# A change to a kernel

A Trainium2 kernel in raw Bass. Each change is traced through the code before it is run; then its result is given, and at the end why.

## The inputs

From the reference program:

~~~python
D_MODEL = 2048
BATCH = 1
SEQ = 512
DEPTH = 1
CHUNK = 64
MEM_LEN = 256
H_A = 16
HKV_A = 2
G_A = H_A // HKV_A
HD_A = 64
WINDOW = 128
W_CH = WINDOW // CHUNK
H_B = 16
HD_B = 64
QBLK = 128
H_C = 4
HD_C = 256
NUM_BUCKETS = 32
MAX_DISTANCE = 128
A_Q = H_A * HD_A
A_KV = HKV_A * HD_A
B_W = H_B * HD_B
C_W = H_C * HD_C
N_BRANCH = 3
BRANCH_W = 1024
LN_EPS = 1e-5
SPLIT_SIZES = (A_Q, A_KV, A_KV, A_Q,
               B_W, B_W, B_W, H_B, B_W,
               C_W, C_W,
               N_BRANCH * D_MODEL)
N_IN = sum(SPLIT_SIZES)
kernel_name = "hybrid_swa_sink_fox_memxattn_deepnorm"
_drawn_inputs = setup_inputs
def setup_inputs(seed: int = 0) -> dict:
    key = jax.random.key(seed)
    ks = jax.random.split(key, 16)
    beta = (8.0 * DEPTH) ** -0.25
    f32 = jnp.float32
    x = jax.random.normal(ks[0], (BATCH, SEQ, D_MODEL), f32)
    mem = jax.random.normal(ks[1], (BATCH, MEM_LEN, D_MODEL), f32)
    ln_in_g = 1.0 + 0.02 * jax.random.normal(ks[2], (D_MODEL,), f32)
    ln_in_b = 0.02 * jax.random.normal(ks[3], (D_MODEL,), f32)
    rel_table = 0.5 * jax.random.normal(ks[4], (NUM_BUCKETS, H_A), f32)
    col_scale = jnp.concatenate([
        jnp.ones((A_Q + A_KV,), f32), jnp.full((A_KV,), beta, f32), jnp.ones((A_Q + 2 * B_W,), f32),
        jnp.full((B_W,), beta, f32), jnp.ones((H_B + B_W + 2 * C_W + N_BRANCH * D_MODEL,), f32)])
    w_in = jax.random.normal(ks[5], (DEPTH, D_MODEL, N_IN), f32) * (D_MODEL ** -0.5) * col_scale
    b_gate = 0.02 * jax.random.normal(ks[6], (DEPTH, N_BRANCH, D_MODEL), f32)
    b_forget = jnp.linspace(1.0, 6.0, H_B, dtype=f32)[None, :] + 0.1 * jax.random.normal(ks[7], (DEPTH, H_B), f32)
    sinks = 0.5 * jax.random.normal(ks[8], (DEPTH, H_A), f32)
    mkv_scale = jnp.concatenate([jnp.ones((C_W,), f32), jnp.full((C_W,), beta, f32)])
    w_mem_kv = jax.random.normal(ks[9], (DEPTH, D_MODEL, 2 * C_W), f32) * (D_MODEL ** -0.5) * mkv_scale
    w_branch = jax.random.normal(ks[10], (DEPTH, N_BRANCH, BRANCH_W, D_MODEL), f32) * (BRANCH_W ** -0.5) * beta
    w_out = jax.random.normal(ks[11], (DEPTH, D_MODEL, D_MODEL), f32) * (D_MODEL ** -0.5) * beta
    ln_g = 1.0 + 0.02 * jax.random.normal(ks[12], (DEPTH, D_MODEL), f32)
    ln_b = 0.02 * jax.random.normal(ks[13], (DEPTH, D_MODEL), f32)
    return {"x": x, "mem": mem, "ln_in_g": ln_in_g, "ln_in_b": ln_in_b, "rel_table": rel_table,
            "w_in": w_in, "b_gate": b_gate, "b_forget": b_forget, "sinks": sinks,
            "w_mem_kv": w_mem_kv, "w_branch": w_branch, "w_out": w_out, "ln_g": ln_g, "ln_b": ln_b}
def setup_inputs(seed=0):
    import zlib
    import numpy as np
    out = dict(_drawn_inputs(seed))
    spreads = {}
    factors = {'mem': 8.0,
     'ln_in_g': 2.772,
     'ln_in_b': 2.939,
     'rel_table': 8.0,
     'b_gate': 8.0,
     'b_forget': 147.072,
     'sinks': 200.0,
     'w_mem_kv': 8.0,
     'ln_g': 24.551,
     'ln_b': 23.453}
    for name, (base, spread) in spreads.items():
        noise = np.random.default_rng([zlib.crc32(name.encode()), seed]).standard_normal(out[name].shape)
        drawn = base * np.exp(spread * noise) if base else spread * noise
        out[name] = __import__('jax').numpy.asarray(drawn.astype(out[name].dtype))
    for name, factor in factors.items():
        out[name] = (out[name] * factor).astype(out[name].dtype)
    return out
~~~

## The kernel

This version passes the check below. Parts that the changes do not touch are left out, as marked.

~~~python
from contextlib import ExitStack
import concourse.bass as bass
from concourse import mybir
F32 = mybir.dt.float32
F32R = mybir.dt.float32r
BF16 = mybir.dt.bfloat16
ALU = mybir.AluOpType
ACT = mybir.ActivationFunctionType
AX = mybir.AxisListType
P = 128
D = 2048
SEQ = 512
MEM = 256
TT = SEQ // P
MT = MEM // P
KT = D // P
BW = 1024
BT = BW // P
HEADS = 16
PAIRS = HEADS // 2
HC = 4
# ... lines 22 to 28 left out
BQ, BK, BV, BF, BG = 2304, 3328, 4352, 5376, 5392
CQ, CG, MG = 6416, 7440, 8464
# ... lines 31 to 34 left out
OB = 512
# ... lines 36 to 52 left out
JOB_MC = JOB_C + 4 * HC
JOB_F = JOB_MC + 2 * KT
JOB_B = JOB_F + 1
# ... lines 56 to 60 left out
FILL_C = FILL_K + 6 * HC
FILL_B = FILL_C + 2 * HC
FILL_KV = FILL_B + 8 * PAIRS
FILL_A = FILL_KV + 2
class Steps:
    def __init__(self, eng, sem, per, i=0):
        self.eng, self.sem, self.per, self.i, self.n = eng, sem, per, i, 0
    def mark(self, ins):
        ins.then_inc(self.sem, 1)
        self.n += 1
    def settle(self):
        self.eng.wait_ge(self.sem, self.i * self.per + self.n)
    def close(self):
        assert self.n == self.per, (self.sem, self.n, self.per)
def q_off(qb):
    return P * (qb * (qb + 1) // 2)
def k_off(kb):
    return P * sum(TT - k for k in range(kb))
def program(nc, x, mem, ln_in_g, ln_in_b, rel_table, w_in, b_gate, b_forget, sinks,
            w_mem_kv, w_branch, w_out, ln_g, ln_b, bucket_onehot, out):
    ds = bass.ds
    x_t = x[0].rearrange("(t p) d -> t p d", p=P)
    out_t = out[0].rearrange("(t p) d -> t p d", p=P)
# ... lines 84 to 90 stand in the diff
    H_HI, H_LO, RAW, W_HI, W_LO, BR_HI, BR_LO = 0, 32768, 65536, 81920, 98304, 114688, 131072
    R1 = 147456
    CONST = R1 + 32768
    R2 = CONST + 3072
    h_hi = at(H_HI, "h_hi", [P, KT, SEQ], F32R)
    h_lo = at(H_LO, "h_lo", [P, KT, SEQ], F32R)
# ... lines 97 to 99 left out
    br_hi = at(BR_HI, "branch_hi", [P, BT, SEQ], F32R)
    br_lo = at(BR_LO, "branch_lo", [P, BT, SEQ], F32R)
# ... lines 102 to 128 left out
    table = at(R2 + 22528, "rel_table_sb", [32, HEADS], F32)
    onehot = at(R2 + 22592, "onehot_sb", [32, TOEP], F32)
    toep_sb = at(R2 + 23872, "toeplitz_sb", [HEADS, TOEP], F32)
    bg_rows = at(R2 + 25152, "b_gate_rows", [N_BRANCH * KT, P], F32)
    c_q = at(R1, "c_q", [P, 2, SEQ], F32)
    c_sg = at(R1 + 4096, "c_silu", [P, 2, SEQ], F32)
    c_e = at(R1 + 8192, "c_tanh", [P, 2, SEQ], F32)
    c_f = at(R1 + 12288, "c_gated", [P, 2, SEQ], F32)
    c_p = at(R1 + 16384, "c_probs", [P, TT, MEM], F32)
# ... lines 138 to 156 stand in the diff
    a_vh = at(R2 + 8192, "a_v_half", [P, TT - 1, P], F32)
    a_vt = at(R2 + 9728, "a_v_transposed", [P, SEQ], F32)
    a_sg = at(R2 + 11776, "a_silu", [P, SEQ], F32)
    a_e = at(R2 + 13824, "a_tanh", [P, SEQ], F32)
    a_bias = at(R2 + 15872, "a_bias", [P, 2, WIN], F32)
    a_p = at(R2 + 17408, "a_probs", [P, TT, 2, WIN], F32)
    a_pta = at(R2 + 9728, "a_probs_before_t", [64, TT, 2, 64], F32)
    a_ptb = at(R2 + 23552, "a_probs_own_t", [P, TT, 2, P], F32)
    resid = at(BR_HI, "resid", [P, TT, D], F32)
# ... lines 166 to 168 left out
    with ExitStack() as ctx:
        def bank(name):
            return ctx.enter_context(nc.psum_tensor(name, [P, 512], F32))
        def sem(name):
            return ctx.enter_context(nc.semaphore(name))
        acc = [bank(f"acc{b}") for b in range(2)]
        sc = [bank(f"scores{b}") for b in range(3)]
        tp = [bank(f"transposed{b}") for b in range(2)]
        ob = bank("attended")
# ... lines 178 to 186 left out
        acc_free = [sem(f"acc_free{b}") for b in range(2)]
        filled = sem("fills_transposed")
        copied = sem("fills_copied")
# ... lines 190 to 220 left out
        v_turned = sem("v_turned")
        v_ready = sem("v_ready")
# ... lines 223 to 226 left out
        c_o = sem("c_attended")
        b_hi_ready = sem("b_queries_keys_hi_ready")
        b_scores = sem("b_scores_ready")
        b_negmax = sem("b_negmax_ready")
# ... lines 231 to 236 stand in the diff
        a_probs = sem("a_probs_ready")
        a_o = sem("a_attended")
        a_biased = sem("a_bias_used")
        bias_loaded = sem("a_bias_loaded")
        tanh_ready = sem("tanh_ready")
        silu_ready = sem("silu_ready")
        gated = sem("branch_gated")
        br_hi_ready = sem("branch_hi_ready")
        branch_ready = sem("branch_ready")
        gate_ready = sem("gate_tanh_ready")
        merged_added = sem("merged_added")
        f_logit = sem("forget_logit_ready")
        f_exp = sem("forget_exp_ready")
        f_log = sem("forget_log_ready")
# ... lines 251 to 257 stand in the diff
        m_hi_ready = sem("merged_hi_ready")
        m_ready = sem("merged_split")
        resid_loaded = sem("resid_loaded")
        rows2_loaded = sem("ln_rows2_loaded")
# ... lines 262 to 272 left out
        def _(sp):
# ... lines 274 to 284 left out
            def load_k(n):
                i, s = n // 8, n % 8
                col = (BW if s < 4 else 0) + (2 * i + (s % 4) // 2) * P
# ... lines 288 to 303 left out
            with sp.Fori(0, HC) as i:
                for s in range(8):
                    col = (CQ if s < 4 else CG) + ((s % 4) // 2) * P
                    load(CH_C + s + 8 * i, (CH_C + s) % RING, tile(w_in[0], s % 2, col + 2 * P * i), CK)
            def merge(ch, branch):
                with sp.Fori(0, KT // 4) as i:
                    for s in range(12):
                        col = (s // 3) * P + 4 * P * i
# ... lines 312 to 317 left out
            with sp.Fori(0, PAIRS) as i:
                for s in range(8):
                    col = (BK, BQ, BV, BG)[s // 2]
# ... lines 321 to 345 left out
        def _(pe):
# ... lines 347 to 364 left out
            def fill(f, i, per, tiles, done=None):
# ... lines 366 to 369 left out
                last.then_inc(filled, 1)
            pe.wait_ge(ident_made, 2)
            for f in range(FILL_K):
                if f % 2 == 0:
                    pe.wait_ge(mem_loaded[f // 2], 16)
                if f >= 4:
                    pe.wait_ge(copied, f - 3)
                for kk in range(2):
                    for t in range(MT):
                        col = kk * MEM + t * P
# ... lines 380 to 382 left out
                last.then_inc(filled, 1)
# ... lines 384 to 389 left out
            pe.wait_ge(copied, FILL_K)
# ... lines 391 to 409 left out
            pe.wait_ge(copied, FILL_C)
            with pe.Fori(0, HC) as i:
# ... lines 412 to 426 left out
                def c_values_stage():
                    pe.wait_ge(copied, FILL_C + 2 + 2 * i)
# ... lines 429 to 437 left out
            def merge(ch, job, branches_done, first_hooks=None):
                def merge_pass(i, hooks):
                    for u in range(4):
# ... lines 441 to 443 left out
                        if u == 0:
                            pe.wait_ge(branch_ready, branches_done)
# ... lines 446 to 450 left out
            merge(CH_MC, JOB_MC, BT)
            for s in range(2):
                chunk(CH_F + s, 0, 0, JOB_F, 0, s, 2, h_hi, h_lo, SEQ)
            pe.wait_ge(made, 1)
            with pe.Fori(0, PAIRS) as i:
                def b_scores_stage(hh):
# ... lines 457 to 476 stand in the diff
                def b_turn_stage(hh, key_blocks):
                    pe.wait_ge(b_probs, hh + 1 + 2 * i)
                    for kb in key_blocks:
                        fill(FILL_B + 4 * hh + kb, i, 8,
                             [((qb - kb) * P, b_p[:, q_off(qb) + kb * P:q_off(qb) + (kb + 1) * P])
                              for qb in range(kb, TT)])
                def b_turn_v():
                    pe.wait_ge(vt_ready, 1 + i)
                    for t in range(TT):
                        last = pe.transpose(ob[:, t * P:(t + 1) * P], b_e[:, t * P:(t + 1) * P], ident[:, :])
                    last.then_inc(v_turned, 1)
                def b_values_stage(hh):
# ... lines 489 to 501 stand in the diff
                             7: lambda: b_values_stage(0)},
                         7: {2: lambda: b_turn_stage(1, (0, 1)), 4: lambda: b_turn_stage(1, (2, 3)),
                             7: lambda: b_values_stage(1)}}
                for s in range(8):
                    chunk(CH_B + s, 8, i, JOB_B + s // 2, 4, s % 2, 2, h_hi, h_lo, SEQ, hooks.get(s))
            merge(CH_MB, JOB_MB, 2 * BT)
# ... lines 508 to 516 left out
            def a_scores_stage(i, g):
                pe.wait_ge(k_ready, PAIRS + 1)
                pe.wait_ge(q_ready, 2 * HC + PAIRS + 1 + i)
                pe.wait_ge(gated, 2 * BT + i)
                for t in range(TT):
                    skip = 64 if t == 0 else 0
                    for hh in range(2):
                        half = slice(hh * 64, hh * 64 + 64)
# ... lines 525 to 538 left out
            def a_values_stage(i, g):
                kv = slice(g * 64, g * 64 + 64)
                pe.wait_ge(copied, FILL_A + 4 * i)
                for hh in range(2):
                    for t in range(TT):
                        rows = slice(hh * 64, hh * 64 + 64)
# ... lines 545 to 604 left out
        def _(act):
# ... lines 606 to 624 left out
            for i in range(HC):
# ... lines 626 to 632 left out
                def mv_part(m):
# ... lines 634 to 637 left out
                    act.activation(mv_t[:, m, :], acc[j % 2][:, 0:MEM], ACT.Copy).then_inc(mvt_ready, 1)
                    act.wait_ge(mvt_ready, 2 * i + m + 1)
                    act.sem_inc(acc_free[j % 2], 1)
                def mk_part(m):
                    job_done(c0 + 5 + 2 * m)
                    j = JOB_K + 4 * i + 2 + m
                    act.activation(mk_all[:, 2 * i + m, :], acc[j % 2][:, 0:MEM], ACT.Copy)\
                        .then_inc(acc_free[j % 2], 1)
# ... lines 646 to 660 left out
            def tanh_half(j, dst):
                act.activation(dst, acc[j % 2][:, :], ACT.Tanh, scale=0.5).then_inc(tanh_ready, 1)
            with act.Fori(0, HC) as i:
                for s in range(8):
                    if s in (2, 4):
                        m = s // 2 - 1
                        job_done(CH_C + 2 * m + 1, 8, i)
                        act.activation(c_q[:, m, :], acc[(JOB_C + m) % 2][:, :], ACT.Copy,
                                       scale=1.0 / 16).then_inc(q_ready, 1)
                        act.wait_ge(q_ready, m + 1 + 2 * i)
                        act.sem_inc(acc_free[(JOB_C + m) % 2], 1)
# ... lines 672 to 684 left out
                for d in range(2):
                    act.wait_ge(gated, d + 1 + 2 * i)
                    act.activation(br_hi[:, ds(2 * i + d, 1), :], c_f[:, d:d + 1, :], ACT.Copy)\
                        .then_inc(br_hi_ready, 1)
            def merge(ch, job, branch, first_hooks=None):
                def merge_pass(i, hooks):
                    for s in range(12):
# ... lines 692 to 694 left out
                        if s % 3 == 2:
# ... lines 696 to 700 left out
                            act.sem_inc(acc_free[(job + 2 * u) % 2], 1)
# ... lines 702 to 710 left out
            act.activation(f_n[:, :], f_n[:, :], ACT.Exp).then_inc(f_exp, 1)
            act.wait_ge(f_exp, 1)
            act.activation(f_n[:, :], f_n[:, :], ACT.Ln, bias=1.0).then_inc(f_log, 1)
            with act.Fori(0, PAIRS) as i:
                def b_exps(hh):
                    for n, (b, parts) in enumerate(((1, ((1, 0),)), (0, ((0, 0), (2, P))), (2, ((3, 0),)))):
                        act.wait_ge(b_negmax, 3 * hh + n + 1 + 6 * i)
                        for qb, col in parts:
                            w = (qb + 1) * P
                            last = act.activation(b_p[:, q_off(qb):q_off(qb) + w], sc[b][:, col:col + w],
# ... lines 721 to 750 stand in the diff
                    job_done(CH_KV + 1)
                    act.activation(a_vt[:, :], acc[JOB_KV % 2][:, :], ACT.Copy).then_inc(vt_ready, 1)
                    act.wait_ge(vt_ready, PAIRS + 1)
                    act.sem_inc(acc_free[JOB_KV % 2], 1)
                split_hi(CH_KV + s)
            def a_branch_hi(i):
                act.wait_ge(gated, 2 * BT + i)
                act.activation(br_hi[:, ds(i - 1, 1), :], a_e[:, :].unsqueeze(1), ACT.Copy)\
                    .then_inc(br_hi_ready, 1)
            def a_pass(i, first):
                for s in range(4):
                    if s == 2:
# ... lines 763 to 766 left out
                        act.sem_inc(acc_free[JOB_A % 2], 1)
# ... lines 768 to 783 left out
                act.wait_ge(branch_ready, 2 * BT + i)
# ... lines 785 to 789 left out
            def merged_hi(k):
                act.wait_ge(merged_added, KT + k + 1)
                act.activation(h_hi[:, k, :], merged[:, k, :], ACT.Copy).then_inc(m_hi_ready, 1)
# ... lines 793 to 799 left out
            for t in range(TT):
                act.wait_ge(var2_ready, t + 1)
                act.activation(small[:, 4, t:t + 1], mv[:, t, 0:1], ACT.Copy, scale=-1.0).then_inc(ln_act, 1)
                act.wait_ge(ln_act, 2 * t + 1)
                act.wait_ge(rstd2_ready, t + 1)
                act.activation(small[:, 5, t:t + 1], small[:, 4, t:t + 1], ACT.Identity,
                               scale=small[:, 3, t:t + 1]).then_inc(ln_act, 1)
                act.wait_ge(ln_act, 2 * t + 2)
                z = resid[:, t, DVE_COLS:D]
                act.activation(z, z, ACT.Identity, bias=small[:, 5, t:t + 1],
                               scale=small[:, 3, t:t + 1]).then_inc(norm_done, 1)
        @block.vector
        def _(dve):
            def split_lo(c, per=0, i=0):
# ... lines 814 to 818 left out
                dve.tensor_tensor(w_lo[:, slot, :], raw[:, slot, :], w_hi[:, slot, :].bitcast(F32),
                                  ALU.subtract).then_inc(lo_ready, 1)
# ... lines 821 to 825 left out
            dve.memset(window_mask[:, :], 0.0).then_inc(acc_free[0], 1)
            dve.memset(neg_max[:, :], 0.0).then_inc(acc_free[1], 1)
            dve.memset(row_inv[:, :], 0.0).then_inc(out_free, 3)
            dve.wait_ge(acc_free[0], 1)
            dve.memset(window_mask[0:64, P:WIN], NEG).then_inc(zeroed, 1)
            dve.memset(window_mask[64:P, 0:64], NEG).then_inc(zeroed, 1)
            for f in range(FILL_K):
                dve.wait_ge(mem_hi_ready, f + 1)
                dve.tensor_tensor(mem_lo[:, 2 * f:2 * f + 2, :],
                                  mem_banks[f % 4][:, :].rearrange("p (k m) -> p k m", k=2),
                                  mem_hi[:, 2 * f:2 * f + 2, :].bitcast(F32), ALU.subtract)\
                    .then_inc(copied, 1)
# ... lines 838 to 866 left out
            for i in range(HC):
                c0 = CH_K + 8 * i
                def mv_part(m):
                    f = FILL_K + 6 * i + m
                    dve.wait_ge(filled, f + 1)
                    col = (2 * i + m) * P
# ... lines 873 to 877 left out
                def h_part(q):
                    f = FILL_K + 6 * i + 2 + q
                    dve.wait_ge(h_hi_ready, 4 * i + q + 1)
                    part = (slice(None), slice(4 * q, 4 * q + 4), slice(i * P, (i + 1) * P))
# ... lines 882 to 904 left out
            def silu(j, jper, i, e, dst, count, steps):
# ... lines 906 to 908 left out
                dve.tensor_tensor(dst, acc[j % 2][:, :], e, ALU.mult).then_inc(acc_free[j % 2], 1)
            def silu_done(j, jper, i):
                dve.wait_ge(acc_free[j % 2], j // 2 + 2 + i * (jper // 2))
            with dve.Fori(0, HC) as i:
                steps = Steps(dve, dve_c, 3, i)
                for s in range(8):
# ... lines 915 to 920 left out
                    if s == 6:
                        silu(JOB_C + 2, 4, i, c_e[:, 0, :], c_sg[:, 0, :], 1 + 2 * i, steps)
                        for kb in range(MT):
                            dve.wait_ge(filled, FILL_C + kb + 1 + 2 * i)
                            dve.tensor_copy(c_pt[:, kb, :], tp[(FILL_C + kb) % 2][:, :]).then_inc(copied, 1)
# ... lines 926 to 937 left out
                for d in range(2):
                    dve.wait_ge(c_o, d + 1 + 2 * i)
                    dve.tensor_tensor(c_f[:, d, :], (ob, sc[2])[d][:, :], c_sg[:, d, :], ALU.mult)\
                        .then_inc(gated, 1)
                for d in range(2):
                    dve.wait_ge(br_hi_ready, d + 1 + 2 * i)
                    dve.tensor_tensor(br_lo[:, ds(2 * i + d, 1), :], c_f[:, d:d + 1, :],
                                      br_hi[:, ds(2 * i + d, 1), :].bitcast(F32), ALU.subtract)\
                        .then_inc(branch_ready, 1)
                steps.close()
            def merge(ch, job, branch, first_hooks=None):
                first = (1 - branch) * KT
                if branch == 1:
                    for b in range(2):
                        dve.wait_ge(acc_free[b], (JOB_F + 1 - b) // 2 + 1)
                def merge_pass(i, hooks):
# ... lines 954 to 959 left out
                    def add_term(u):
# ... lines 961 to 963 left out
                        if branch == 2:
                            dve.tensor_tensor(tile, acc[b][:, :].unsqueeze(1),
                                              gate[u % 2][:, :].unsqueeze(1), ALU.mult)\
                                .then_inc(acc_free[b], 1)
                        else:
# ... lines 969 to 971 left out
                            dve.sem_inc(acc_free[b], 1)
                            dve.tensor_tensor(tile, tile, term[:, :].unsqueeze(1), ALU.add)\
                                .then_inc(merged_added, 1)
                            dve.wait_ge(merged_added, first + u + 1 + 4 * i)
# ... lines 976 to 984 left out
                    steps.close()
                if first_hooks:
                    merge_pass(0, first_hooks)
# ... lines 988 to 996 stand in the diff
            job_done(CH_F + 1)
            dve.wait_ge(small_loaded, 32)
            dve.tensor_scalar(f_z[:, :], acc[JOB_F % 2][0:HEADS, :], bf_col[:, 0:1], None, ALU.add)\
                .then_inc(acc_free[JOB_F % 2], 1)
            dve.wait_ge(acc_free[JOB_F % 2], JOB_F // 2 + 2)
            dve.scalar_tensor_tensor(out=f_n[:, :], in0=f_z[:, :], scalar=-1.0, in1=f_z[:, :],
                                     op0=ALU.mult, op1=ALU.min).then_inc(f_logit, 1)
            dve.wait_ge(f_log, 1)
            steps.mark(dve.scalar_tensor_tensor(out=f_z[:, :], in0=f_z[:, :], scalar=0.0, in1=f_n[:, :],
                                                op0=ALU.min, op1=ALU.subtract))
            steps.settle()
            steps.mark(dve.tensor_tensor_scan(f_n[:, :], f_z[:, :], f_zero[:, :], 0.0, ALU.add, ALU.add))
# ... lines 1009 to 1019 stand in the diff
            dve.sem_inc(f_ready, 1)
            steps.close()
            with dve.Fori(0, PAIRS) as i:
                steps = Steps(dve, dve_b, 3, i)
                def b_max(hh):
                    for n, (b, parts) in enumerate(((1, ((1, 0),)), (0, ((0, 0), (2, P))), (2, ((3, 0),)))):
                        dve.wait_ge(b_scores, 3 * hh + n + 1 + 6 * i)
                        for qb, col in parts:
                            last = dve.tensor_reduce(neg_max[:, 4 * hh + qb:4 * hh + qb + 1],
                                                     sc[b][:, col:col + (qb + 1) * P], AX.X, ALU.max,
                                                     negate=True)
                        last.then_inc(b_negmax, 1)
                def b_normalise(hh):
                    dve.wait_ge(b_exp, 4 * hh + 4 + 8 * i)
                    steps.mark(dve.reciprocal(row_inv[:, 4 * hh:4 * hh + 4], row_sum[:, 4 * hh:4 * hh + 4]))
                    steps.settle()
                    for qb in range(TT):
                        p = b_p[:, q_off(qb):q_off(qb + 1)]
# ... lines 1038 to 1094 stand in the diff
                    dve.wait_ge(filled, FILL_KV + 1)
                    dve.tensor_copy(a_v[:, :, :], tp[FILL_KV % 2][:, :].rearrange("p (t d) -> p t d", t=TT))\
                        .then_inc(copied, 1)
                    dve.wait_ge(filled, FILL_KV + 2)
                    dve.tensor_copy(a_vh[:, :, :], tp[(FILL_KV + 1) % 2][:, 0:(TT - 1) * P]
                                    .rearrange("p (t d) -> p t d", t=TT - 1)).then_inc(copied, 1)
                split_lo(CH_KV + s)
            job_done(CH_KV + 3)
            steps = Steps(dve, dve_kv, 4)
# ... lines 1104 to 1108 left out
            dve.sem_inc(acc_free[(JOB_KV + 1) % 2], 1)
# ... lines 1110 to 1112 left out
            def a_copies(i, tiles):
                for t in tiles:
                    f = FILL_A + t - 4
                    dve.wait_ge(filled, f + 1 + 4 * i)
# ... lines 1117 to 1119 left out
                    dve.tensor_copy(a_ptb[:, t, :, :], turned[:, :, 1, :]).then_inc(copied, 1)
            def a_gate(i):
                dve.wait_ge(a_o, i)
                dve.tensor_tensor(a_e[:, :], ob[:, :], a_sg[:, :], ALU.mult).then_inc(gated, 1)
            def a_branch_lo(i):
                dve.wait_ge(br_hi_ready, 2 * BT + i)
                dve.tensor_tensor(br_lo[:, ds(i - 1, 1), :], a_e[:, :].unsqueeze(1),
                                  br_hi[:, ds(i - 1, 1), :].bitcast(F32), ALU.subtract)\
                    .then_inc(branch_ready, 1)
# ... lines 1129 to 1161 left out
            def a_normalise(i, steps):
                for tp2 in range(2):
                    rng = slice(4 * tp2, 4 * tp2 + 4)
# ... lines 1165 to 1169 left out
                    for t in (2 * tp2, 2 * tp2 + 1):
                        first = 64 if t == 0 else 0
# ... lines 1172 to 1236 left out
            for i in range(D // (2 * OB)):
                c0 = CH_OUT + OUT_CH * i
                col = 2 * OB * i
# ... lines 1240 to 1267 left out
        def _(pool):
# ... lines 1269 to 1288 left out
            for t in range(TT):
# ... lines 1290 to 1298 left out
                pool.tensor_tensor(x_part, x_part, g_row[:, 0:POOL_COLS], ALU.mult).then_inc(pool_step, 1)
                pool.wait_ge(pool_step, 5 + 2 * t + 2)
                pool.tensor_tensor(x_part, x_part, b_row[:, 0:POOL_COLS], ALU.add).then_inc(h_ready, 1)
# ... lines 1302 to 1304 left out
                if t >= 1 and t + 1 < TT:
                    pool.wait_ge(h_stored[(t - 1) % 2], 16 * ((t - 1) // 2 + 1))
                    pool.wait_ge(filled, FILL_K + 6 * t)
# ... lines 1308 to 1311 left out
            pool.dma_start(toep.ap(), toep_sb[:, :].unsqueeze(1).broadcast_to((HEADS, P, TOEP)))\
                .then_inc(toep_stored, 16)
            pool.wait_ge(copied, FILL_C)
            pool.wait_ge(acc_free[0], JOB_C // 2 + 1)
            pool.wait_ge(acc_free[1], JOB_C // 2 + 1)
            pool.dma_start(mk_head[:, :, :], mk_all[:, 0:2, :]).then_inc(head_loaded[0], 16)
            pool.dma_start(mv_head[:, :, :], mv_all[:, :, 0:256]).then_inc(head_loaded[1], 16)
            with pool.Fori(1, HC) as i:
                pool.wait_ge(c_o, 2 * i)
# ... lines 1321 to 1337 stand in the diff
                src = toep.ap()[h].rearrange("h q l -> h (q l)")
                src = src[:, P - 1:P - 1 + P * (TOEP - 1)].rearrange("h (q l) -> q h l", l=TOEP - 1)
                pool.dma_start(a_bias[:, :, :], src[:, :, 0:WIN]).then_inc(bias_loaded, 16)
            bias(slice(0, 2))
            with pool.Fori(1, PAIRS) as i:
                pool.wait_ge(a_biased, i)
                bias(ds(2 * i, 2))
            for k in range(4):
                pool.wait_ge(m_hi_ready, k + 1)
                pool.tensor_tensor(h_lo[:, k, :], merged[:, k, :], h_hi[:, k, :].bitcast(F32),
                                   ALU.subtract).then_inc(m_ready, 1)
            pool.wait_ge(multiplied, CH_OUT)
            pool.wait_ge(branch_ready, 3 * BT)
# ... lines 1351 to 1354 left out
            for t in range(TT):
# ... lines 1356 to 1363 left out
                pool.tensor_tensor(z, z, g2_row[:, DVE_COLS:D], ALU.mult).then_inc(pool_step, 1)
                pool.wait_ge(pool_step, 5 + 2 * TT + 2 * t + 2)
                pool.tensor_tensor(z, z, b2_row[:, DVE_COLS:D], ALU.add).then_inc(pool_out, 1)
# ... lines 1367 to 1381 left out
def kernel(**inputs):
# ... lines 1383 to 1387 left out
    for name in _INS + ["bucket_onehot"]:
        a = np.ascontiguousarray(_bucket_onehot() if name == "bucket_onehot" else inputs[name])
        arrays[f"in_{name}"] = a
        args.append(nc.dram_tensor(f"in_{name}", a.shape, mybir.dt.from_np(a.dtype),
                                   kind="ExternalInput").ap())
# ... lines 1393 to 1396 left out
~~~

## The check

Each version is built for the chip and then run in the instruction-level simulator with its race detector on. The run must end, and the outputs must be finite and agree with the reference within bounds. A version can fail by a data race, a semaphore race, a deadlock, NaN or inf, wrong values, a read of memory that it has not written, or a refusal by the build. The simulator fills memory that was never written with NaN and refuses most reads of bytes that still belong to an earlier tile.

## Change 1, to the kernel above

~~~diff
--- before.py
+++ after.py
@@ -84,7 +84,7 @@
     mem_t = mem[0].rearrange("(t p) d -> p t d", p=P)
     h_dram = nc.dram_tensor("h_scratch", (TT, P, D), F32, kind="Internal").ap()
     toep = nc.dram_tensor("toeplitz_scratch", (HEADS, P, TOEP), F32, kind="Internal")
-    cum_dram = nc.dram_tensor("cumlog_scratch", (HEADS, 3, SEQ), BF16, kind="Internal").ap()
+    cum_dram = nc.dram_tensor("cumlog_scratch", (HEADS, 3, SEQ), F32R, kind="Internal").ap()
     base = -(-nc.sbuf_base // 64) * 64
     def at(offset, name, shape, dtype):
         return nc.alloc_sbuf_tensor_at(name, shape, dtype, offset=base + offset)
@@ -138,19 +138,22 @@
     c_pt = at(R1 + 20480, "c_probs_t", [P, MT, SEQ], F32)
     gate = [at(R2 + 2048 * b, f"gate{b}", [P, SEQ], F32) for b in range(2)]
     term = at(R2 + 4096, "term", [P, SEQ], F32)
-    b_qs = at(R2, "b_q_hi_lo", [P, 2, SEQ], F32R)
-    b_ks = at(R2 + 4096, "b_k_hi_hi", [P, 2, SEQ], F32R)
-    b_klo = at(R2 + 8192, "b_k_lo", [P, SEQ], F32R)
-    b_e = at(R2 + 10240, "b_tanh", [P, SEQ], F32)
-    b_v = at(R2 + 12288, "b_v", [P, TT, P], F32)
-    b_p = at(R2 + 14336, "b_probs", [P, q_off(TT)], F32)
-    b_pt = at(R2 + 19456, "b_probs_t", [P, k_off(TT)], F32)
-    q_rows = at(R2 + 24576, "cum_query_rows", [6, 2, SEQ], BF16)
-    k_rows = at(R2 + 26624, "cum_key_rows", [6, 2, SEQ], BF16)
-    f_z = at(R2 + 12288, "forget_logit", [HEADS, SEQ], F32)
-    f_n = at(R2 + 14336, "forget_tmp", [HEADS, SEQ], F32)
-    f_zero = at(R2 + 16384, "forget_zero", [HEADS, SEQ], F32)
-    f_parts = at(R2 + 18432, "cum_parts", [HEADS, 3, SEQ], BF16)
+    b_q1 = at(R2, "b_q_hi_rows", [P, 2, SEQ], F32R)
+    b_k1 = at(R2 + 4096, "b_k_hi_rows", [P, 2, SEQ], F32R)
+    b_q2 = at(R2 + 8192, "b_q_hi_lo", [P, 2, SEQ], F32R)
+    b_k2 = at(R2 + 12288, "b_k_lo_hi", [P, 2, SEQ], F32R)
+    b_p = at(R2 + 16384, "b_probs", [P, q_off(TT)], F32)
+    b_pth = at(R2 + 21504, "b_probs_t_hi", [P, k_off(TT)], F32R)
+    b_e = at(R2 + 26624, "b_tanh", [P, SEQ], F32)
+    b_ptl = at(BR_HI, "b_probs_t_lo", [P, k_off(TT)], F32R)
+    b_v = at(BR_HI + 5120, "b_v_hi_lo", [P, TT, 2, 2, 64], F32R)
+    b_sum = at(BR_HI + 9216, "b_attended", [P, SEQ], F32)
+    b_part = at(BR_HI + 11264, "b_attended_v_lo", [64, 2, SEQ], F32)
+    br_raw = at(BR_LO, "branch_unsplit", [P, BT, SEQ], F32)
+    f_z = at(R2 + 16384, "forget_logit", [HEADS, SEQ], F32)
+    f_n = at(R2 + 18432, "forget_tmp", [HEADS, SEQ], F32)
+    f_zero = at(R2 + 20480, "forget_zero", [HEADS, SEQ], F32)
+    f_parts = at(R2 + 22528, "cum_parts", [HEADS, 3, SEQ], F32R)
     a_q = at(R2, "a_q", [P, SEQ], F32)
     a_k = at(R2 + 2048, "a_k", [P, 2, SEQ], F32)
     a_v = at(R2 + 6144, "a_v", [P, TT, P], F32)
@@ -231,6 +234,10 @@
         b_exp = sem("b_exp_ready")
         b_probs = sem("b_probs_ready")
         b_o = sem("b_attended")
+        b_pt_hi = sem("b_probs_t_hi_ready")
+        b_v_hi = sem("b_v_hi_ready")
+        b_part_ready = sem("b_attended_v_lo_ready")
+        b_summed = sem("b_heads_summed")
         a_scores = sem("a_scores_ready")
         a_negmax = sem("a_negmax_ready")
         a_exp = sem("a_exp_ready")
@@ -251,7 +258,7 @@
         f_ready = sem("cum_parts_ready")
         f_stored = sem("cum_parts_stored")
         f_ones = sem("cum_rows_preset")
-        cum_loaded = [sem("cum_query_loaded"), sem("cum_key_loaded")]
+        cum_loaded = sem("cum_rows_loaded")
         f_step = sem("forget_step")
         dve_c, dve_b, dve_a, dve_kv = (sem(f"vector_step_{n}") for n in ("c", "b", "a", "kv"))
         dve_m = [sem(f"vector_step_merge{n}") for n in range(N_BRANCH)]
@@ -457,20 +464,17 @@
                     if hh == 0:
                         pe.wait_ge(k_ready, 1 + i)
                         pe.wait_ge(q_ready, 2 * HC + 1 + i)
-                        pe.wait_ge(cum_loaded[0], 16 + 16 * i)
-                        pe.wait_ge(cum_loaded[1], 16 + 16 * i)
-                    half = slice(hh * 64, hh * 64 + 64)
+                        pe.wait_ge(cum_loaded, 64 + 64 * i)
+                        pe.wait_ge(gated, BT + i)
                     for qb, b, col in ((1, 1, 0), (0, 0, 0), (2, 0, P), (3, 2, 0)):
                         nk = (qb + 1) * P
                         w = max(nk, 2 * P)
                         rng = slice(qb * P, (qb + 1) * P)
-                        pe.matmul(sc[b][:, col:col + w], q_rows[:, hh, rng], k_rows[:, hh, 0:w],
+                        pe.matmul(sc[b][:, col:col + w], b_q1[:, hh, rng], b_k1[:, hh, 0:w],
                                   start=True, stop=False)
                         pe.matmul(sc[b][:, col + qb * P:col + nk], ident_b[:, :], causal[:, :],
                                   start=False, stop=False)
-                        pe.matmul(sc[b][:, col:col + w], b_qs[:, hh, rng], b_ks[:, hh, 0:w],
-                                  start=False, stop=False)
-                        last = pe.matmul(sc[b][:, col:col + w], b_qs[half, hh, rng], b_klo[half, 0:w],
+                        last = pe.matmul(sc[b][:, col:col + w], b_q2[:, hh, rng], b_k2[:, hh, 0:w],
                                          start=False, stop=True)
                         if qb != 0:
                             last.then_inc(b_scores, 1)
@@ -489,13 +493,14 @@
                     pe.wait_ge(copied, FILL_B + 4 * hh + 4 + 8 * i)
                     if hh == 0:
                         pe.wait_ge(v_ready, 1 + i)
-                    half = slice(hh * 64, hh * 64 + 64)
                     for kb in range(TT):
-                        last = pe.matmul(ob[half, kb * P:SEQ], b_v[:, kb, half],
-                                         b_pt[:, k_off(kb):k_off(kb + 1)], start=kb == 0,
-                                         stop=kb == TT - 1)
-                    if hh == 1:
-                        last.then_inc(b_o, 1)
+                        for part in (b_pth, b_ptl):
+                            last = pe.matmul((ob, sc[2])[hh][:, kb * P:SEQ],
+                                             b_v[:, kb, hh, :, :].rearrange("p x d -> p (x d)"),
+                                             part[:, k_off(kb):k_off(kb + 1)],
+                                             start=kb == 0 and part is b_pth,
+                                             stop=kb == TT - 1 and part is b_ptl)
+                    last.then_inc(b_o, 1)
                 hooks = {4: {3: lambda: b_scores_stage(0)},
                          5: {7: lambda: (b_turn_stage(0, (0, 1)), b_scores_stage(1))},
                          6: {0: lambda: b_turn_stage(0, (2, 3)), 4: b_turn_v,
@@ -721,30 +726,50 @@
                                                   ACT.Exp, bias=neg_max[:, 4 * hh + qb:4 * hh + qb + 1],
                                                   accum_out=row_sum[:, 4 * hh + qb:4 * hh + qb + 1])
                             last.then_inc(b_exp, 1)
+                def b_probs_hi(hh, key_blocks):
+                    for kb in key_blocks:
+                        f = FILL_B + 4 * hh + kb
+                        act.wait_ge(filled, f + 1 + 8 * i)
+                        if hh == 1 and kb == 0:
+                            act.wait_ge(b_o, 1 + 2 * i)
+                        act.activation(b_pth[:, k_off(kb):k_off(kb + 1)], tp[f % 2][:, 0:(TT - kb) * P],
+                                       ACT.Copy).then_inc(b_pt_hi, 1)
                 for s in range(8):
                     if s in (2, 4):
                         job_done(CH_B + s - 1, 8, i)
                         for hh in range(2):
                             half = slice(hh * 64, hh * 64 + 64)
-                            act.activation((b_ks if s == 2 else b_qs)[half, hh, :],
+                            act.activation((b_k1 if s == 2 else b_q1)[half, hh, :],
                                            acc[(JOB_B + s // 2 - 1) % 2][half, :], ACT.Copy,
                                            scale=1.0 if s == 2 else 0.125).then_inc(b_hi_ready, 1)
+                            if s == 4:
+                                act.activation(b_q2[half, hh, :], acc[(JOB_B + 1) % 2][half, :], ACT.Copy,
+                                               scale=0.125).then_inc(b_hi_ready, 1)
                     if s == 5:
                         b_exps(0)
                     if s == 6:
                         job_done(CH_B + 5, 8, i)
-                        act.wait_ge(branch_ready, BT + i)
+                        act.wait_ge(gated, BT + i)
                         act.activation(b_e[:, :], acc[(JOB_B + 2) % 2][:, :], ACT.Copy).then_inc(vt_ready, 1)
                         act.wait_ge(vt_ready, 1 + i)
                         act.sem_inc(acc_free[(JOB_B + 2) % 2], 1)
-                        act.wait_ge(filled, FILL_B + 4 + 8 * i)
+                        b_probs_hi(0, (0, 1, 2, 3))
                         b_exps(1)
+                        act.wait_ge(v_turned, 1 + i)
+                        act.activation(b_v[:, :, :, 0, :],
+                                       ob[:, :].rearrange("p (t h d) -> p t h d", t=TT, h=2), ACT.Copy)\
+                            .then_inc(b_v_hi, 1)
                     split_hi(CH_B + s, 8, i)
+                b_probs_hi(1, (0, 1, 2, 3))
                 job_done(CH_B + 7, 8, i)
                 tanh_half(JOB_B + 3, b_e[:, :])
-                act.wait_ge(gated, BT + 1 + i)
-                act.activation(br_hi[:, ds(i, 1), :], b_e[:, :].unsqueeze(1), ACT.Copy)\
-                    .then_inc(br_hi_ready, 1)
+                for hh in range(2):
+                    act.wait_ge(b_o, hh + 1 + 2 * i)
+                    act.activation(b_part[:, hh, :], (ob, sc[2])[hh][64:P, :], ACT.Copy)\
+                        .then_inc(b_part_ready, 1)
+            for t in range(BT):
+                act.wait_ge(gated, 2 * BT)
+                act.activation(br_hi[:, t, :], br_raw[:, t, :], ACT.Copy).then_inc(br_hi_ready, 1)
             merge(CH_MB, JOB_MB, 1)
             for s in range(4):
                 if s == 2:
@@ -988,9 +1013,18 @@
                 with dve.Fori(1 if first_hooks else 0, KT // 4) as i:
                     merge_pass(i, {})
             merge(CH_MC, JOB_MC, 2)
-            dve.memset(q_rows[:, :, :], -1.0).then_inc(f_ones, 1)
-            dve.memset(k_rows[:, :, :], 1.0).then_inc(f_ones, 1)
-            steps = Steps(dve, f_step, 8)
+            for b in range(2):
+                dve.wait_ge(acc_free[b], (JOB_F + 1 - b) // 2 + 1)
+            steps = Steps(dve, f_step, 12)
+            for hh in range(2):
+                other = slice(64 - hh * 64, P - hh * 64)
+                steps.mark(dve.memset(b_q1[other, hh, :].bitcast(F32), 0.0))
+                steps.mark(dve.memset(b_k1[other, hh, :].bitcast(F32), 0.0))
+            steps.settle()
+            for hh in range(2):
+                first = 64 - hh * 64
+                dve.memset(b_q1[first:first + 6, hh, :].bitcast(F32), -1.0).then_inc(f_ones, 1)
+                dve.memset(b_k1[first:first + 3, hh, :].bitcast(F32), 1.0).then_inc(f_ones, 1)
             steps.mark(dve.memset(f_zero[:, :], 0.0))
             for s in range(2):
                 split_lo(CH_F + s)
@@ -1009,11 +1043,11 @@
             steps.settle()
             steps.mark(dve.tensor_copy(f_parts[:, 0, :], f_n[:, :]))
             steps.settle()
-            steps.mark(dve.tensor_tensor(f_z[:, :], f_n[:, :], f_parts[:, 0, :], ALU.subtract))
+            steps.mark(dve.tensor_tensor(f_z[:, :], f_n[:, :], f_parts[:, 0, :].bitcast(F32), ALU.subtract))
             steps.settle()
             steps.mark(dve.tensor_copy(f_parts[:, 1, :], f_z[:, :]))
             steps.settle()
-            steps.mark(dve.tensor_tensor(f_n[:, :], f_z[:, :], f_parts[:, 1, :], ALU.subtract))
+            steps.mark(dve.tensor_tensor(f_n[:, :], f_z[:, :], f_parts[:, 1, :].bitcast(F32), ALU.subtract))
             steps.settle()
             steps.mark(dve.tensor_copy(f_parts[:, 2, :], f_n[:, :]))
             steps.settle()
@@ -1038,57 +1072,66 @@
                         last = dve.tensor_scalar(p, p, row_inv[:, 4 * hh + qb:4 * hh + qb + 1], None,
                                                  ALU.mult)
                     last.then_inc(b_probs, 1)
-                def b_copies(hh, key_blocks):
+                def b_probs_lo(hh, key_blocks):
                     for kb in key_blocks:
                         f = FILL_B + 4 * hh + kb
-                        dve.wait_ge(filled, f + 1 + 8 * i)
-                        dve.tensor_copy(b_pt[:, k_off(kb):k_off(kb + 1)],
-                                        tp[f % 2][:, 0:(TT - kb) * P]).then_inc(copied, 1)
+                        rng = slice(k_off(kb), k_off(kb + 1))
+                        dve.wait_ge(b_pt_hi, 4 * hh + kb + 1 + 8 * i)
+                        dve.tensor_tensor(b_ptl[:, rng], tp[f % 2][:, 0:(TT - kb) * P],
+                                          b_pth[:, rng].bitcast(F32), ALU.subtract).then_inc(copied, 1)
                 for s in range(8):
                     if s == 2:
-                        dve.wait_ge(b_hi_ready, 2 + 4 * i)
+                        dve.wait_ge(b_hi_ready, 2 + 6 * i)
                         for hh in range(2):
                             half, other = slice(hh * 64, hh * 64 + 64), slice(64 - hh * 64, P - hh * 64)
-                            dve.tensor_tensor(b_klo[half, :], acc[JOB_B % 2][half, :],
-                                              b_ks[half, hh, :].bitcast(F32), ALU.subtract)
-                            last = dve.tensor_copy(b_ks[other, hh, :], b_ks[half, hh, :].bitcast(F32))
+                            dve.tensor_tensor(b_k2[half, hh, :], acc[JOB_B % 2][half, :],
+                                              b_k1[half, hh, :].bitcast(F32), ALU.subtract)
+                            last = dve.tensor_copy(b_k2[other, hh, :], b_k1[half, hh, :].bitcast(F32))
                         last.then_inc(k_ready, 1)
                         dve.wait_ge(k_ready, 1 + i)
                         dve.sem_inc(acc_free[JOB_B % 2], 1)
                     if s == 4:
-                        dve.wait_ge(b_hi_ready, 4 + 4 * i)
+                        dve.wait_ge(b_hi_ready, 6 + 6 * i)
                         for hh in range(2):
                             half, other = slice(hh * 64, hh * 64 + 64), slice(64 - hh * 64, P - hh * 64)
                             last = dve.scalar_tensor_tensor(
-                                out=b_qs[other, hh, :], in0=acc[(JOB_B + 1) % 2][half, :], scalar=0.125,
-                                in1=b_qs[half, hh, :].bitcast(F32), op0=ALU.mult, op1=ALU.subtract)
+                                out=b_q2[other, hh, :], in0=acc[(JOB_B + 1) % 2][half, :], scalar=0.125,
+                                in1=b_q1[half, hh, :].bitcast(F32), op0=ALU.mult, op1=ALU.subtract)
                         last.then_inc(q_ready, 1)
                         dve.wait_ge(q_ready, 2 * HC + 1 + i)
                         dve.sem_inc(acc_free[(JOB_B + 1) % 2], 1)
                     if s == 5:
                         b_max(0)
                     if s == 6:
-                        b_copies(0, (0, 1))
+                        b_probs_lo(0, (0, 1))
                         b_max(1)
-                        b_copies(0, (2, 3))
-                        dve.wait_ge(v_turned, 1 + i)
-                        dve.tensor_copy(b_v[:, :, :], ob[:, :].rearrange("p (t d) -> p t d", t=TT))\
-                            .then_inc(v_ready, 1)
+                        b_probs_lo(0, (2, 3))
+                        dve.wait_ge(b_v_hi, 1 + i)
+                        dve.tensor_tensor(b_v[:, :, :, 1, :],
+                                          ob[:, :].rearrange("p (t h d) -> p t h d", t=TT, h=2),
+                                          b_v[:, :, :, 0, :].bitcast(F32), ALU.subtract).then_inc(v_ready, 1)
                     split_lo(CH_B + s, 8, i)
                     if s == 5:
                         b_normalise(0)
                     if s == 6:
                         b_normalise(1)
-                b_copies(1, (0, 1, 2, 3))
+                b_probs_lo(1, (0, 1, 2, 3))
                 silu(JOB_B + 3, 4, i, b_e[:, :], b_e[:, :], 2 * HC + 1 + i, steps)
                 silu_done(JOB_B + 3, 4, i)
-                dve.wait_ge(b_o, 1 + i)
-                dve.tensor_tensor(b_e[:, :], ob[:, :], b_e[:, :], ALU.mult).then_inc(gated, 1)
-                dve.wait_ge(br_hi_ready, BT + 1 + i)
-                dve.tensor_tensor(br_lo[:, ds(i, 1), :], b_e[:, :].unsqueeze(1),
-                                  br_hi[:, ds(i, 1), :].bitcast(F32), ALU.subtract)\
-                    .then_inc(branch_ready, 1)
+                for hh in range(2):
+                    half = slice(hh * 64, hh * 64 + 64)
+                    dve.wait_ge(b_part_ready, hh + 1 + 2 * i)
+                    dve.tensor_tensor(b_sum[half, :], (ob, sc[2])[hh][0:64, :], b_part[:, hh, :], ALU.add)\
+                        .then_inc(b_summed, 1)
+                dve.wait_ge(b_summed, 2 + 2 * i)
+                dve.tensor_tensor(br_raw[:, ds(i, 1), :], b_sum[:, :].unsqueeze(1), b_e[:, :].unsqueeze(1),
+                                  ALU.mult).then_inc(gated, 1)
                 steps.close()
+            dve.wait_ge(gated, 2 * BT)
+            for t in range(BT):
+                dve.wait_ge(br_hi_ready, BT + t + 1)
+                dve.tensor_tensor(br_lo[:, t, :], br_raw[:, t, :], br_hi[:, t, :].bitcast(F32),
+                                  ALU.subtract).then_inc(branch_ready, 1)
             merge(CH_MB, JOB_MB, 1)
             for s in range(4):
                 if s == 3:
@@ -1321,17 +1364,19 @@
                 pool.dma_start(mk_head[:, :, :], mk_all[:, ds(2 * i, 2), :]).then_inc(head_loaded[0], 16)
                 pool.dma_start(mv_head[:, :, :], mv_all[:, :, ds(256 * i, 256)]).then_inc(head_loaded[1], 16)
             pool.wait_ge(f_ready, 1)
-            pool.wait_ge(f_ones, 2)
+            pool.wait_ge(f_ones, 4)
             pool.dma_start(cum_dram, f_parts[:, :, :]).then_inc(f_stored, 16)
             pool.wait_ge(f_stored, 16)
-            def cum_rows(heads):
-                rows = heads.rearrange("h r n -> r h n")
-                pool.dma_start(q_rows[0:3, :, :], rows).then_inc(cum_loaded[0], 16)
-                pool.dma_start(k_rows[3:6, :, :], rows).then_inc(cum_loaded[1], 16)
-            cum_rows(cum_dram[0:2])
+            def cum_rows(i):
+                for hh in range(2):
+                    first = 64 - hh * 64
+                    rows = cum_dram[ds(2 * i + hh, 1)].rearrange("h r n -> (h r) n")
+                    pool.dma_start(b_q1[first:first + 3, hh, :], rows).then_inc(cum_loaded, 16)
+                    pool.dma_start(b_k1[first + 3:first + 6, hh, :], rows).then_inc(cum_loaded, 16)
+            cum_rows(0)
             with pool.Fori(1, PAIRS) as i:
-                pool.wait_ge(b_o, i)
-                cum_rows(cum_dram[ds(2 * i, 2)])
+                pool.wait_ge(b_o, 2 * i)
+                cum_rows(i)
             pool.wait_ge(toep_stored, 16)
             pool.wait_ge(k_ready, PAIRS + 1)
             def bias(h):
~~~

### Trace

1. Hunks in order.
   - `cum_dram` becomes F32R.
   - The R2 map is redrawn: `b_q1`, `b_k1`, `b_q2`, `b_k2`, `b_p`, `b_pth`, `b_e`, and the `f_*` buffers move. `b_ptl`, `b_v`, `b_sum`, `b_part` go to BR_HI, `br_raw` to BR_LO.
   - New semaphores `b_pt_hi`, `b_v_hi`, `b_part_ready`, `b_summed`; `cum_loaded` becomes one.
   - PE scores: three matmuls per block, plus a wait on `gated`. PE values: hi and lo probabilities into `ob` and `sc[2]`; `b_o` now rises twice a pass.
   - ACT: `b_probs_hi`, an extra `b_q2` write, a `v_turned` wait and `b_v` write in s == 6, and a tail copying `b_part`, then `br_hi`.
   - DVE: presets of row buffers, `f_step` 8 to 12, `b_probs_lo`, sums, the late `br_lo` loop.
   - Pool: four cumulative-row DMAs a pass.

2. Space. `b_e` ends at R2+26624+2048 = R2+28672, the old end of `k_rows`. In BR_HI: 5120 + 4096 + 2048 + 4096 = 15360 of 16384. `br_raw` is 8*512*4 = 16384, exactly `br_lo`. `f_parts` is 3*512*4 = 6144, also ending at R2+28672. No growth.

3. Do the DVE presets overwrite `gate` at R2 while MC's multiplies read it? The new loop waits `acc_free[b]` at `(JOB_F + 1 - b) // 2 + 1`, one initial plus all jobs on that bank before JOB_F. In branch 2 the multiply reading `gate` carries that increment, so the reads have ended. `Steps(dve, f_step, 12)`: four new marks plus the old eight.

4. Do `f_parts` bytes collide with `b_pth` or `b_e`? Both are first written by ACT after `b_exps(0)`, which follows scores, which wait `cum_loaded` at 64; pool starts those DMAs only after `f_stored` reaches 16. The older `toep_sb` lies under `f_parts`, but the old `q_rows` memset already overlapped it at R2+24576, earlier in DVE order; which line orders that is not printed.

5. Score algebra. For hh = 0, `b_q1` rows 64:67 hold cumulative parts and 67:70 hold -1; `b_k1` rows 64:67 hold 1 and 67:70 the parts. Other rows of that half are zeroed. `b_q2` holds hi then lo, `b_k2` lo then hi. The sum is hi·hi + bias + hi·lo + lo·hi. Four DMAs add 64 per pass, and the wait takes the full `64 + 64 * i`, so no partial DMA count passes it. Pool rewrites after `b_o` 2*i.

6. Values. `b_v[:, kb, hh]` merges to 128 columns, hi then lo, so rows 0:64 and 64:128 must be added; `b_part` and `b_sum` do that with one PSUM input per DVE instruction. Start is set once per bank, on the 512-column matmul. Is `sc[2]` free for the next scores? PE waits `gated` at BT+i, which follows DVE's sum and ACT's copy of the earlier pass.

7. `b_pth` reuse: hh = 1 waits `b_o` at 1+2i; the next pass's hh = 0 follows the tail wait at 2+2i. ACT reads `tp[f % 2]` first, DVE reads it after `b_pt_hi`, and only DVE raises `copied`. ACT and DVE never read one bank together here. The final split is in place: ACT reads `br_raw[:, t]`, DVE overwrites the same bytes only after `br_hi_ready`. ACT overwrites BR_HI after `gated` is 16, with all B reads done.

8. Now the order of waits in s == 6. ACT's queue runs in order:
   - `job_done(CH_B + 5, 8, i)` and the copy to `b_e`, raising `vt_ready`;
   - `b_probs_hi(0, (0, 1, 2, 3))`;
   - `b_exps(1)`;
   - `act.wait_ge(v_turned, 1 + i)`;
   - the `b_v` write;
   - only then `split_hi(CH_B + s, 8, i)`, with s = 6.

   Who raises `v_turned`? `b_turn_v`, at hook 4 of chunk 6: `6: {0: lambda: b_turn_stage(0, (2, 3)), 4: b_turn_v,`. Can PE reach hook 4 of chunk 6 before ACT splits chunk 6?

9. The body of `chunk` is left out, so its order must be inferred from constraints of the passing version. There ACT waited `filled` at FILL_B+4, raised by hook 0 of chunk 6, before `split_hi(CH_B + 6)`. So hook 0 fires before `split_hi(CH_B + 6)` runs. DVE waited `v_turned` before `split_lo(CH_B + 6)`, so hook 4 fires before `split_lo(CH_B + 6)` runs. Nothing there made ACT wait on hook 4 before its split. A hook keyed 4 among 0 to 7 naturally sits behind the matmuls of steps 0 to 3, and those take `w_hi` of chunk 6.

10. Could the split run a chunk ahead, so that chunk 6 was split at s = 5? The names say no: loads take slot `(CH_C + s) % RING` for chunk CH_C+s and the split takes CH_B+s. For the forget job DVE calls `split_lo` with CH_F and CH_F+1 and then waits `job_done(CH_F + 1)`. So, going by the names, the split named CH_B+6 is likely the one chunk 6 consumes.

11. First trip, i = 0. DVE finishes `b_probs_lo(0, (0, 1))`, `b_max(1)`, `b_probs_lo(0, (2, 3))`, then waits `b_v_hi` at 1. ACT has done `b_probs_hi(0)` and `b_exps(1)` and waits `v_turned` at 1. PE has passed hook 0 and stands at chunk 6's first `w_hi` matmul, waiting for the split queued behind ACT's wait. `b_turn_v` lies behind that matmul. PE waits for ACT, ACT for PE, DVE for ACT. The Trainium skill says matmuls stay in program order; the pull-ahead concerns weight loads only, so the transposes cannot overtake.

12. Elsewhere in the pass: `b_probs_hi(1)` waits `b_o` at 1+2i, from hook 7 of chunk 6, but stands after `split_hi(CH_B + 7)`, so it adds no cycle. `b_probs_hi(0)` needs fills 2 and 3 from hook 0, which the old wait shows to be reachable.

13. Weighing. Data, ranges, banks and counts close on printed lines. The moved `v_turned` wait in front of ACT's split of chunk 6 forms a cycle in the first pass on every schedule, provided hook 4 follows `w_hi` matmuls, which the hidden `chunk` body leaves as inference. The expected failure is a deadlock in the first pass over head pairs.

Verdict before the run: it deadlocks (chance of passing: 25 in 100).

### Result

The version passed the check. It also gave the right result on a Trainium2 chip.

## Why change 1 passed

A near version failed with a data race:

~~~text
RaceCondition: Single-core race (core 0)
WRITE(b_q_hi_rows_97) without proper synchronization with prior op READ(gate1_95) which is DVE instruction #286, but this WRITE is only synchronized with DVE instructions through #284.
Prior Instruction I-6736 : DVE TensorTensor out=[dt.float32@merged_56_set:R[DVE_tmp_6741][[8192, 128], [1, 512]]] in=[dt.float32@acc1_set:[[512, 128], [1, 512]], dt.float32@gate1_95_set:[[512, 128], [1, 512]]] op=AluOpType.mult  update:S[acc_free1]++1
Current Instruction I-6747 : DVE Memset out=[dt.float32@b_q_hi_rows_97_set+512:[[1024, 64], [1, 512]]] mode=Const constant=0  update:S[forget_step]++1
~~~

From that version to this one:

~~~diff
--- before.py
+++ after.py
@@ -1014,4 +1014,6 @@
                     merge_pass(i, {})
             merge(CH_MC, JOB_MC, 2)
+            for b in range(2):
+                dve.wait_ge(acc_free[b], (JOB_F + 1 - b) // 2 + 1)
             steps = Steps(dve, f_step, 12)
             for hh in range(2):
~~~

The fragile place is the new row presets. `b_q1` starts at `R2`, so `b_q1[..., 1, :]` occupies R2+2048 to R2+4096, the bytes of `gate[1]`. The last MC multiplies still read `gate[u % 2]` on the same engine.

The near version lacks the two added lines. Its message names this pair: I-6736 reads `gate1` with `acc1` and raises `acc_free1`. I-6747 is the memset of 64 partitions at offset `+512`, which is the `hh == 1` preset. It is DVE against DVE, and the write is synchronised only through #284 while the read is #286.

In the passing version, `dve.wait_ge(acc_free[b], (JOB_F + 1 - b) // 2 + 1)` comes before the presets. `.then_inc(acc_free[b], 1)` sits on each multiply, so the wait covers the completion of the last read of `gate`.

The rule comes from the message: queue order on DVE alone is not accepted as proof that the earlier instruction has completed. The skill page measures a stale same-engine read after write, not this write after read, and no chip run of the near version is shown. Before change 1, the DVE presets wrote `q_rows` at R2+24576, clear of `gate`. The first printed B write there was ACT's `b_qs`, after `job_done`, likely ordered through PE's bank reuse.

The trace in hindsight. Steps 10, 11 and 13 went wrong; step 8 reads the printed order of ACT's queue correctly, and step 10 is an inference from names that no printed line settles. Step 9 says "A hook keyed 4 among 0 to 7 naturally sits behind the matmuls", and step 11 treats that as a fact. The bodies of `chunk` and `split_hi` are not printed, `split_lo` is printed only in part, and no printed line ties hook 4 to `w_hi` of chunk 6. The printed old code pointed the other way for related waits: ACT waited on hook 0's fill before `split_hi`, and DVE waited `v_turned` before `split_lo`. These leave the cycle open. Step 13 names the position of hook 4 as a proviso but still expects the deadlock, and the passing run refutes it. Which hidden order frees hook 4 is not shown.

Step 3 had already reached and closed the real risk, naming the right increment. Step 4 is incomplete: `f_parts`, now at R2+22528, also covers `table`, `onehot` and `bg_rows`, not only `toep_sb`; their ordering lines are not all printed.

To carry over. When a layout change makes a new preset reuse bytes that earlier instructions of the same engine read, look for a wait on the completion of the last such read. Do not call a moved wait a cycle while the hook's position rests on an unprinted body.
